# A change to a kernel

A Trainium2 kernel in Tile. Each change is traced through the code before it is run; then its result is given, and at the end why.

## The inputs

From the reference program:

~~~python
D_MODEL = 1024
BATCH = 1
SEQ = 1024
DEPTH = 1
DEC_BATCH = 8
DEC_SEQ = 8
PAST_LEN = 2048
PAGE_SIZE = 128
N_HEADS = 8
QK_NOPE = 64
QK_ROPE = 32
V_DIM = 64
Q_LORA = 256
KV_LORA = 256
MLA_WIDTH = N_HEADS * V_DIM
ATTN_SCALE = 1.0 / math.sqrt(QK_NOPE + QK_ROPE)
ROPE_BASE = 10000.0
Q_BLOCK = 128
LRU_WIDTH = 512
LRU_BLOCKS = 8
LRU_BLOCK = LRU_WIDTH // LRU_BLOCKS
CONV_W = 4
LRU_C = 8.0
EPS = 1e-6
IN_WIDTHS = (Q_LORA, KV_LORA, QK_ROPE, MLA_WIDTH, LRU_WIDTH, LRU_WIDTH, D_MODEL, D_MODEL)
IN_COLS = sum(IN_WIDTHS)
kernel_name = 'hybrid_mla_rglru_decode_step'
~~~

The reference program's inputs, by name, type and shape:

~~~text
x_prompt: float32 [1, 1024, 1024]
x_sample: float32 [8, 8, 1024]
c_prompt: float32 [1, 1024]
c_sample: float32 [8, 1024]
cache_ckv: float32 [1, 160, 128, 256]
cache_kpe: float32 [1, 160, 128, 32]
state_conv: float32 [1, 8, 3, 512]
state_lru: float32 [1, 8, 512]
page_table: int32 [8, 16]
ada_w: float32 [1, 1024, 3072]
ada_b: float32 [1, 3072]
norm_w: float32 [1, 1024]
w_in: float32 [1, 1024, 4128]
q_norm_w: float32 [1, 256]
kv_norm_w: float32 [1, 256]
w_uq: float32 [1, 256, 8, 96]
w_uk: float32 [1, 256, 8, 64]
w_uv: float32 [1, 256, 8, 64]
conv_w: float32 [1, 4, 512]
conv_b: float32 [1, 512]
lru_wa: float32 [1, 8, 64, 64]
lru_ba: float32 [1, 512]
lru_wx: float32 [1, 8, 64, 64]
lru_bx: float32 [1, 512]
lru_lambda: float32 [1, 512]
w_oa: float32 [1, 512, 1024]
w_ob: float32 [1, 512, 1024]
w_out: float32 [1, 1024, 1024]
final_norm_w: float32 [1024]
~~~

## The kernel

This version passes the check below. Parts that the changes do not touch are left out, as marked.

~~~python
import math
from contextlib import ExitStack
import concourse.bass as bass
import concourse.tile as tile
from concourse import bass_utils, mybir
from concourse._compat import with_exitstack
from concourse.masks import make_identity
F32 = mybir.dt.float32
F32R = mybir.dt.float32r
BF16 = mybir.dt.bfloat16
I32 = mybir.dt.int32
AF = mybir.ActivationFunctionType
OP = mybir.AluOpType
AX = mybir.AxisListType
PSUM = bass.MemoryType.PSUM
P = 128
D = 1024
NP = 1024
NB, NT = 8, 8
NS = NB * NT
N = NP + NS
KC = D // P
H = 8
PAGES = 16
EPS = 1e-6
SCALE = 1.0 / math.sqrt(96.0)
NEG = -1e30
GRP = [(0, 364), (364, 362), (726, 362)]
NU = 3 + NP + NB * 11
NC = NU - 3
CGRP = [(0, 372), (372, 370), (742, 370)]
V_BSH, V_BSC, V_NW, V_QW, V_CW, V_CB, V_BA, V_BX, V_LAM, V_H0, V_ST = 0, 8, 16, 24, 26, 42, 46, 50, 54, 58, 90
V_ALL = V_ST + 4 * 24
C_SEL, C_SELP, C_SELS, C_SUB, C_ALL = 0, 16, 144, 208, 209
@with_exitstack
def trunk_step(ctx: ExitStack, tc: tile.TileContext, a, o):
    nc = tc.nc
    V, S, G, T = nc.vector, nc.scalar, nc.gpsimd, nc.tensor
    PACE = 7.1
    def f(ap):
        return ap.bitcast(F32)
    def split(hi, lo, src):
        S.copy(hi, src)
        V.tensor_tensor(lo, src, f(hi), OP.subtract)
    clk = [0.0]
    def cost(out):
        return max(0.03, 4.18e-4 * math.prod(out.shape[1:]))
    def mm(out, lhs, rhs, start, stop):
        clk[0] += cost(out)
        T.matmul(out, lhs, rhs, start=start, stop=stop)
    def tp(out, x, eye):
        clk[0] += cost(out)
        T.transpose(out, x, eye)
    def mm4(out, lhs, rhs, start, stop, beside=1):
        clk[0] += 4 * cost(out) / beside
        T.matmul(out, lhs, rhs, start=start, stop=stop)
    def mm3(out, lhs, rhs, start, stop):
        clk[0] += 3 * cost(out)
        T.matmul(out, lhs[0], rhs[0], start=start, stop=False)
        T.matmul(out, lhs[0], rhs[1], start=False, stop=False)
        T.matmul(out, lhs[1], rhs[0], start=False, stop=stop)
    def pool(stack, name, bufs=1, **kw):
        return stack.enter_context(tc.tile_pool(name=name, bufs=bufs, reuse_waits="tile", **kw))
    const = pool(ctx, "const")
    state = pool(ctx, "state", 4)
    dram = ctx.enter_context(tc.tile_pool(name="dram", bufs=1, space=bass.MemoryType.DRAM))
    g_dram = dram.tile([20, P, N], F32, name="g_dram")
    vec = const.tile([P, V_ALL], F32, name="vec")
    cst = const.tile([P, C_ALL], F32, name="cst")
    sgs = const.tile([P, D], F32, name="sgs")
# ... lines 71 to 74 left out
    ident = const.tile([P, P], F32, name="ident")
    make_identity(nc, ident)
    ident_b = const.tile([P, P], BF16, name="ident_b")
    V.tensor_copy(ident_b, ident)
    ident_r = const.tile([P, P], F32R, name="ident_r")
    V.tensor_copy(ident_r, ident)
    mneg = const.tile([P, P], BF16, name="mneg")
    V.memset(mneg, 0.0)
    G.affine_select(mneg, mneg, pattern=[[-1, P]], compare_op=OP.is_ge, fill=NEG, base=0, channel_multiplier=1)
    nhalf = const.tile([P, 1], F32, name="nhalf")
    V.memset(nhalf, -0.5)
    epst = const.tile([P, 1], F32, name="epst")
    V.memset(epst, EPS)
    ats = const.tile([P, 4, NS], F32, name="ats")
    def rms_pow(out, ss, width, tmp):
        n = out.shape[0]
        G.tensor_scalar(tmp, ss, 1.0 / width, EPS, OP.mult, OP.add)
        G.tensor_tensor(out, tmp, nhalf[:n], OP.pow)
    w_u0 = [state.tile([P, KC, P], F32R, name=f"wu{x}", tag="L") for x in "hl"]
    L = {c: state.tile([P, NU], F32, name=f"L{c}", tag="L") for c in (2, 3)}
    with ExitStack() as px_:
        hp = pool(px_, "hp", side="right")
        rk = hp.tile([P, 9, 64], F32, name="rk")
        kvw = hp.tile([P, 256], F32, name="kvw")
        sc = hp.tile([P, KC, 32], F32, name="sc")
        hs = hp.tile([P, KC, NS], F32, name="hs")
        wp_ctx = ExitStack()
        wp = pool(wp_ctx, "wp", 2, side="right")
        hh = [hp.tile([P, N], F32R, name=f"hh{k}") for k in range(KC)]
        hl = [hp.tile([P, N], F32R, name=f"hl{k}") for k in range(KC)]
        def weights(src, halves=(0, 1), w=None):
            w = w or [wp.tile([P, KC, P], F32R, name=f"w{x}") for x in ("hi", "lo")]
            for j in halves:
                raw = wp.tile([P, 512], F32, name="wraw", bufs=3)
                raw = raw.rearrange("p (k j) -> p k j", k=KC // 2)
                nc.sync.dma_start(raw, src[:, 4 * j:4 * j + 4])
                split(w[0][:, 4 * j:4 * j + 4], w[1][:, 4 * j:4 * j + 4], raw)
            return w
        def u_evac(c, ps, g):
            s, n = GRP[g]
            m = min(n, NP - s)
            S.copy(L[c][:, 3 + s:3 + s + m], ps[:, :m])
            if m < n:
                S.copy(L[c][:, 3 + NP:].rearrange("p (b t) -> p b t", b=NB)[:, :, 3:],
                       ps[:, m:n].rearrange("p (b t) -> p b t", b=NB))
        with ExitStack() as pb, tc.manual_schedule(engines={mybir.EngineType.PE}):
            p1 = pool(pb, "p1", 2)
            pj = pool(pb, "pj1", 4, space=PSUM)
            pt = pool(pb, "pt1", 2, space=PSUM)
            px = pool(pb, "px1", 2, space=PSUM)
            S.activation(sc, cT, AF.Sigmoid)
            V.tensor_tensor(sc, sc, cT, OP.mult)
            lam = vec[:, V_LAM:V_LAM + 4]
            sp = const.tile([P, 8], F32, name="sp")
            sw = const.tile([P, 6, 4], F32, name="sw")
            V.tensor_scalar(sw[:, 0], lam, -1.0, None, OP.mult)
            V.tensor_tensor(sw[:, 1], sw[:, 0], lam, OP.min)
            S.activation(sw[:, 2], sw[:, 1], AF.Exp)
            V.tensor_scalar(sw[:, 3], sw[:, 2], 2.0, None, OP.add)
            V.reciprocal(sw[:, 3], sw[:, 3])
            V.tensor_tensor(sw[:, 3], sw[:, 3], sw[:, 2], OP.mult)
            V.tensor_tensor(sw[:, 4], sw[:, 3], sw[:, 3], OP.mult)
            V.tensor_scalar(sw[:, 5], sw[:, 4], 1.0 / 19, None, OP.mult)
            for n in range(8, 0, -1):
                V.scalar_tensor_tensor(sw[:, 5], sw[:, 5], 1.0 / (2 * n + 1), sw[:, 4], OP.add, OP.mult)
            V.scalar_tensor_tensor(sw[:, 5], sw[:, 5], 1.0, sw[:, 3], OP.add, OP.mult)
# ... lines 141 to 144 left out
            bsc1 = p1.tile([P, 8], F32, name="bsc1", bufs=1)
            V.tensor_scalar(bsc1, vec[:, V_BSC:V_BSC + 8], 1.0, None, OP.add)
            aff = p1.tile([P, KC, 2, 16], F32, name="aff", bufs=1)
            xT = p1.tile([P, KC, N], F32, name="xT", bufs=1)
            def ada_load(k):
                aw = p1.tile([P, KC, 256], F32, name="aw", bufs=3)
                nc.sync.dma_start(aw, a["ada_ss"][k])
                return aw
            def ada_sum(aw):
                ps = px.tile([P, 256], F32, name="pada", tag="px")
                for j in range(KC):
                    t = j % 4
                    T.matmul(ps[32 * t:32 * t + 32, :], sc[:, j, :], aw[:, j, :], start=j < 4, stop=j >= 4)
                sa = p1.tile([P, 256], F32, name="sa")
                S.copy(sa, ps)
                return sa
            def ada_turn(k, sa):
                ps = px.tile([P, 2, 4, 32], F32, name="padt", tag="px")
                for j in range(2):
                    T.transpose(ps[:, j].rearrange("p t c -> p (t c)"), sa[:, j * P:(j + 1) * P], ident)
                s = p1.tile([P, 2, 9], F32, name="ads")
                V.tensor_reduce(s, ps.rearrange("p j t c -> p j c t")[:, :, 0:9, :], AX.X, OP.add)
                V.tensor_scalar(aff[:, k, 0, 0:9], s[:, 0, :], vec[:, V_BSH + k:V_BSH + k + 1], None, OP.add)
                V.tensor_scalar(aff[:, k, 1, 0:9], s[:, 1, :], bsc1[:, k:k + 1], vec[:, V_NW + k:V_NW + k + 1],
                                OP.add, OP.mult)
            xs = {}
            def x_load(i):
                n = P if i < 8 else NS
                if i == 6:
                    xs[6] = p1.tile([P, KC, 256], F32, name="aw", bufs=3).rearrange("p a b -> p (a b)")
                    xs[6], xs[7] = xs[6][:, :D], xs[6][:, D:]
                elif i != 7:
                    xs[i] = p1.tile([P, D], F32, name="x", bufs=6)
                nc.sync.dma_start(xs[i][:n], a["xp"][i * P:(i + 1) * P] if i < 8 else a["xs"])
            def x_norm(i):
                n, x = P if i < 8 else NS, xs[i]
                st = p1.tile([P, 4], F32, name="st", bufs=4)
                S.activation(L[3][:n, :D], x[:n], AF.Square, accum_out=st[:n, 0:1])
                rms_pow(st[:n, 2:3], st[:n, 0:1], D, st[:n, 1:2])
                G.tensor_scalar(L[2][:n, i % 2 * P:i % 2 * P + P], ident[:n], 0.0, st[:n, 2:3], OP.mult, OP.add)
            xps = {}
            def x_turn(i):
                n, x = P if i < 8 else NS, xs[i]
                for j in range(2):
                    ps, tag = ((pt, "pt"), (pj, "pj"), (pj, "pj"))[(2 * i + j) % 3]
                    ps = xps[i, j] = ps.tile([P, 4, P], F32, name="pxt", tag=tag)
                    for k in range(4):
                        T.transpose(ps[:, k, :n], x[:n, (4 * j + k) * P:(4 * j + k + 1) * P], ident[:n, :n])
            def x_scale(i):
                n = P if i < 8 else NS
                ps = px.tile([P, P], F32, name="prr", tag="px")
                T.transpose(ps[:, :n], L[2][:n, i % 2 * P:i % 2 * P + P], ident[:n, :n])
                rr = L[2][:, 2 * P + i % 2 * P:2 * P + i % 2 * P + n]
                S.copy(rr, ps[:, :n])
                for j in range(2):
                    V.tensor_tensor(xT[:, 4 * j:4 * j + 4, i * P:i * P + n], xps[i, j][:, :, :n],
                                    rr.rearrange("p t -> p () t").to_broadcast((P, 4, n)), OP.mult)
            def h_part(k, s, n):
                h = L[2 + k % 2][:, :N]
                m = min(s + n, NP)
                G.tensor_scalar(h[:, s:m], xT[:, k, s:m], aff[:, k, 1, 0:1], aff[:, k, 0, 0:1], OP.mult, OP.add)
                if s + n > NP:
                    h3 = hs[:, k].rearrange("p (b t) -> p b t", b=NB)
                    V.tensor_tensor(h3, xT[:, k, NP:].rearrange("p (b t) -> p b t", b=NB),
                                    aff[:, k, 1, 1:9].rearrange("p b -> p b ()").to_broadcast((P, NB, NT)), OP.mult)
                    V.tensor_tensor(h3, h3, aff[:, k, 0, 1:9].rearrange("p b -> p b ()").to_broadcast((P, NB, NT)),
                                    OP.add)
                    split(hh[k][:, NP:], hl[k][:, NP:], hs[:, k])
                split(hh[k][:, s:m], hl[k][:, s:m], h[:, s:m])
            pu = {}
            def u_part(k, c, g):
                s, n = GRP[g]
                if k == 0:
                    pu[c, g] = (pj if g < 2 else pt).tile([P, 512], F32, name=f"pu{c}{g}", tag="pj" if g < 2 else "pt")
                mm3(pu[c, g][:, :n], [w[:, k, :] for w in u01[c]], [hh[k][:, s:s + n], hl[k][:, s:s + n]],
                    k == 0, k == KC - 1)
            for i in range(8):
                x_load(i)
            for i in range(10):
                if i < 9:
                    x_norm(i)
                    x_turn(i)
                if i > 0:
                    x_scale(i - 1)
                if i == 0:
                    x_load(8)
                if i == 2:
                    aw = ada_load(0)
                if i == 3:
                    u01 = [weights(a["w_in"][c], (0,), (w_u0, None)[c]) for c in range(2)]
                    aw1 = ada_load(1)
                if i == 5:
                    sa = ada_sum(aw)
                if i == 6:
                    ada_turn(0, sa)
            aw = ada_load(2)
            h_part(0, *GRP[0])
            h_part(0, *GRP[1])
            h_part(0, *GRP[2])
            sa = ada_sum(aw1)
            for k in range(KC):
                if 0 < k and k + 2 < KC:
                    aw = ada_load(k + 2)
                if k == 0:
                    for c in range(2):
                        weights(a["w_in"][c], (1,), u01[c])
                if k == 3:
                    w_u2 = weights(a["w_in"][2])
                for g in range(3):
                    for c in range(2):
                        u_part(k, c, g)
                    if k + 1 < KC and g == 0:
                        ada_turn(k + 1, sa)
                        for j in range(3):
                            h_part(k + 1, *GRP[j])
                    if k + 2 < KC and g == 1:
                        sa = ada_sum(aw)
            for c in range(2):
                L[c] = state.tile([P, NU], F32, name=f"L{c}", tag="L")
                for g in range(3):
                    u_evac(c, pu[c, g], g)
        pj = pool(px_, "pj", 3, space=PSUM)
        pc = pool(px_, "pc", 5, space=PSUM)
        def bank(name, dtype=F32, shape=(P, 512)):
            return pc.tile(list(shape), dtype, name=name, tag="pc")
        def project(w, done, groups=GRP, beside=()):
            for g, (s, n) in enumerate(groups):
                ps = pj.tile([P, 512], F32, name="pj", tag="pj")
                for k in range(KC):
                    mm3(ps[:, :n], [x[:, k, :] for x in w], [hh[k][:, s:s + n], hl[k][:, s:s + n]],
                        k == 0, k == KC - 1)
                    if k == KC - 1:
                        done(g, s, n, ps)
                    yield
                next(beside, None)
        def gate_sums(k, q):
            aw = wp.tile([P, 512], F32, name="wraw", bufs=3)
            nc.sync.dma_start(aw.rearrange("p (k j) -> p k j", k=4), a["ada_g"][k, :, 4 * q:4 * q + 4])
            yield
            ps = pj.tile([P, P], F32, name="pada", tag="pj")
            for t in range(4):
                mm(ps[32 * t:32 * t + 32, :], sc[:, 4 * q + t, :], aw[:, P * t:P * t + P], start=True, stop=True)
            to = sgs[:, P * k:P * k + P]
            if q == 0:
                V.tensor_copy(to, ps)
            else:
                V.tensor_tensor(to, to, ps, OP.add)
            if k == 7 and q == 1:
                nc.sync.dma_start(sgs[9:10], a["gate_b"])
        def spill(c):
            def done(g, s, n, ps):
                ev = cc.tile([P, 364], F32, name="ev", bufs=2)
                (S.copy if g == 1 else V.tensor_copy)(ev[:, :n], ps[:, :n])
                nc.sync.dma_start(g_dram[c, :, s:s + n], ev[:, :n])
            return done
        def gate_lru(c):
            def done(g, s, n, ps):
                U = L[c]
                sg = cc.tile([P, 364], F32, name="ev", bufs=2)
                S.activation(sg[:, :n], ps[:, :n], AF.Tanh, scale=0.5)
                V.scalar_tensor_tensor(sg[:, :n], sg[:, :n], 1.0, ps[:, :n], OP.add, OP.mult)
                m = min(n, NP - s)
                V.scalar_tensor_tensor(U[:, s:s + m], sg[:, :m], 0.5, U[:, s:s + m], OP.mult, OP.mult)
                if m < n:
                    V.scalar_tensor_tensor(U[:, NP:N].rearrange("p (b t) -> p b t", b=NB),
                                           sg[:, m:n].rearrange("p (b t) -> p b t", b=NB), 0.5,
                                           U[:, NP + 3:NU].rearrange("p (b t) -> p b t", b=NB)[:, :, :8],
                                           OP.mult, OP.mult)
            return done
        tiles = [(c, lambda g, s, n, ps, c=c: u_evac(c, ps, g)) for c in (2, 3)]
# ... lines 315 to 317 left out
        def dense():
            w[0] = w_u2
            def beside(n):
                w[n + 1] = weights(a["w_in"][tiles[n + 1][0] if n + 1 < len(tiles) else 8])
                m = n - 2
                sums = gate_sums(m // 2, m % 2) if 0 <= m < 16 else iter(())
                next(sums, None)
                yield
                next(sums, None)
                yield
            for n, (_, done) in enumerate(tiles):
                yield from project(w[n], done, GRP, beside(n))
        dense_ = dense()
        STEP = 0.46
        def fill(us):
            n = math.ceil(us / STEP)
            for _ in range(n):
                next(dense_, None)
        with ExitStack() as pd:
            cc = pool(pd, "cc", side="right")
            smask = cc.tile([P, NB, 64], BF16, name="smask")
            nc.gpsimd.dma_start(smask, a["smask"])
            isel = cc.tile([P, P], BF16, name="isel")
            V.memset(isel, 0.0)
            V.tensor_copy(isel[0:64, 0:64], ident[0:64, 0:64])
            nc.sync.dma_start(rk, a["ropek"])
            nc.sync.dma_start(kvw, a["kvw"].to_broadcast((P, 256)))
            pt = cc.tile([P, NB], I32, name="pt")
            nc.sync.dma_start(pt, a["pt"])
            idx = cc.tile([P, 5, NB], I32, name="idx")
            V.tensor_scalar(idx[:, 4, :], pt, 8.0, cst[:, C_SUB:C_SUB + 1], OP.mult, OP.add)
            for j in range(4):
                V.tensor_scalar(idx[:, j, :], idx[:, 4, :], 4.0, float(j), OP.mult, OP.add)
            cnew = cc.tile([NS, 512], F32R, name="cnew")
            knew = cc.tile([NS, 64], F32R, name="knew")
            ctn = cc.tile([P, 2, 2, NS], F32R, name="ctn")
            ktn = cc.tile([P, NS], F32R, name="ktn")
            V.memset(f(ktn[64:128]), 0.0)
            qa = cc.tile([P, 2, H, NS], F32, name="qa")
            qr = cc.tile([P, H, NS], F32, name="qr")
            ol = cc.tile([P, 2, H, NS], F32, name="ol")
            kpn = []
            def kv_finish(i, m, ps, tmp_pool, ck_pool):
                tk = slice(i * P, i * P + m)
                sq = tmp_pool.tile([P, 256], F32, name="kvsq")
                st = tmp_pool.tile([P, 4], F32, name="kst", bufs=2)
                S.activation(sq[:m], ps[:m, :256], AF.Square, accum_out=st[:m, 0:1])
                rms_pow(st[:m, 2:3], st[:m, 0:1], 256, st[:m, 1:2])
                ck = ck_pool.tile([P, 256], F32, name="ck", bufs=1 if i == 7 else 2)
                kn = kpn[i // 4][:, i % 4, :] if i < 8 else tmp_pool.tile([P, 64], F32, name="kn")
                V.scalar_tensor_tensor(ck[:m], ps[:m, :256], st[:m, 2:3], kvw[:m], OP.mult, OP.mult)
                kp = tmp_pool.tile([P, 64], F32, name="kp", bufs=2)
# ... lines 370 to 378 left out
            def sample_queries(kq):
                ps = bank("pkvq")
                raws = {}
                for j in range(3):
                    raws[j] = kq.tile([P, 544], F32, name="kqr", bufs=3)
                    nc.sync.dma_start(raws[j], a["w_kvq"][j])
                yield 5.0
                for k in range(KC):
                    for j in range(k + 2, k + 3 if 0 < k < KC - 2 else 0):
                        raws[j] = kq.tile([P, 544], F32, name="kqr", bufs=3)
# ... lines 389 to 393 left out
                for q in range(2):
                    wq.append(kq.tile([P, 4, 2, P], F32, name=f"wq{q}"))
                    nc.sync.dma_start(wq[q], a["w_uq"][4 * q:4 * q + 4].rearrange("h p j c -> p h j c"))
                for j in range(2):
                    wk.append(kq.tile([64, H, P], F32, name=f"wk{j}"))
# ... lines 399 to 402 left out
                ql_ = kq.tile([NS, 256], F32, name="ql_")
                sq = kq.tile([P, 256], F32, name="kvsq")
                st = kq.tile([P, 4], F32, name="kst", bufs=2)
                S.copy(ql_, ps[NS:, :256])
                S.activation(sq[:NS], ql_, AF.Square, accum_out=st[:NS, 0:1])
                rms_pow(st[:NS, 2:3], st[:NS, 0:1], 256, st[:NS, 1:2])
                V.tensor_scalar(sq[:NS], ql_, st[:NS, 2:3], None, OP.mult)
                yield 7.0
                pt_ = bank("pkt", F32, (P, 2, P))
                for j in range(2):
                    tp(pt_[:, j, :NS], ck[:NS, j * P:(j + 1) * P], ident[:NS, :NS])
                split(ctn[:, 0], ctn[:, 1], pt_[:, 0:2, :NS])
                pk = bank("pkn", F32R, (P, P))
# ... lines 416 to 418 left out
                qln = kq.tile([P, 2, NS], F32, name="qln")
                for j in range(2):
                    tp(pt_[:, j, :NS], sq[:NS, j * P:(j + 1) * P], ident[:NS, :NS])
                    V.tensor_scalar(qln[:, j], pt_[:, j, :NS], vec[:, V_QW + j:V_QW + j + 1], None, OP.mult)
                yield 3.0
# ... lines 424 to 429 left out
                t1 = kq.tile([P, 2, 4, 32], F32, name="qt1")
                qt = kq.tile([P, 4, P], F32, name="qt")
# ... lines 432 to 437 left out
                qn = kq.tile([64, 2, 4, NS], F32, name="qn")
                ps = bank("pqa", F32, (P, 4, 2, NS))
                for h in range(4):
                    tp(ps[:, h].rearrange("p q t -> p (q t)"), qt[:, h, :], ident)
                ps = ps.rearrange("p h q t -> p q h t")
                S.copy(qn, ps[0:64])
# ... lines 444 to 452 left out
            def recurrence(p2):
                for c in range(4):
                    U = L[c]
# ... lines 456 to 459 left out
                    cv = p2.tile([P, 9, 3], F32, name="cv", bufs=2)
# ... lines 461 to 464 left out
                    uc = p2.tile([P, NU], F32, name="uc", bufs=2)
# ... lines 466 to 469 left out
                    for q in range(2):
                        raw = p2.tile([P, P], F32, name="gwr", bufs=2)
                        nc.sync.dma_start(raw, a["gate_w"][q, c])
                        w = [p2.tile([P, P], F32R, name=f"gw{x}", bufs=4) for x in "hl"]
# ... lines 474 to 476 left out
                    r = p2.tile([P, NU], F32, name="r")
                    gi = p2.tile([P, NU], F32, name="gi")
                    for s, n in CGRP:
                        uh = p2.tile([P, 372], F32R, name="uh", bufs=2)
                        ul = p2.tile([P, 372], F32R, name="ul", bufs=2)
# ... lines 482 to 490 left out
                    G.tensor_tensor(b, b, uc[:, :NC], OP.mult)
                    S.activation(uc[:, :NC], aa, AF.Square)
                    V.scalar_tensor_tensor(th, uc[:, :NC], 1.0, th, OP.add, OP.mult)
                    S.activation(th, th, AF.Sqrt)
# ... lines 495 to 498 left out
                    lo_ = p2.tile([P, 9], F32, name="lo", bufs=2)
# ... lines 500 to 503 left out
            def interleave(*streams):
                at, live = [0.0] * len(streams), list(streams)
                while any(live):
                    for i, x in enumerate(live):
                        if x and at[i] <= clk[0]:
                            wait = next(x, None)
                            if wait is None:
# ... lines 511 to 517 left out
            with ExitStack() as pq:
                kq = pool(pq, "kq")
                p2 = pool(pq, "p2")
                interleave(recurrence(p2), sample_queries(kq))
            with ExitStack() as pq:
                p4 = pool(pq, "p4")
                qp = [p4.tile([P, 2, 2, H, NT], F32R, name=f"qp{i}") for i in range(2)]
                for x in qp:
# ... lines 526 to 529 left out
                KEY = (0, 2, 1, 3)
# ... lines 531 to 533 left out
                def fetch(b, j):
                    if j == 0:
                        qab = p4.tile([P, 2, 2, H, NT], F32R, name="qab", bufs=2)
# ... lines 537 to 542 left out
                        kr = p4.tile([P, 16, 32], F32, name="kr", bufs=2)
                        nc.gpsimd.indirect_dma_start(kr.rearrange("p k r -> p (k r)"), None, kpe_rows,
                                                     bass.IndirectOffsetOnAxis(ap=idx[:, 4, b:b + 1], axis=0))
                        batch[b] = (qab, qpb, kr, p4.tile([64, 32], F32, name="sst", bufs=2), [])
# ... lines 547 to 549 left out
                    raw = p4.tile([P, 4, 256], F32, name="raw", bufs=2)
                    nc.gpsimd.indirect_dma_start(raw.rearrange("p k r -> p (k r)"), None, ckv_rows,
                                                 bass.IndirectOffsetOnAxis(ap=idx[:, j, b:b + 1], axis=0))
                    nat = p4.tile([P, 2, 4, 256], F32R, name="nat", bufs=2)
                    G.tensor_scalar(nat[:, 0], raw, 1.0, 0.0, OP.mult, OP.add)
                    V.tensor_tensor(nat[:, 1], raw, f(nat[:, 0]), OP.subtract)
                    kn = p4.tile([P, 4, 2, 32], F32R, name="skn", bufs=2)
                    split(kn[:, :, 0, :], kn[:, :, 1, :], kr[:, 4 * j:4 * j + 4])
                    return nat, kn
                def turn_keys(j, got):
# ... lines 560 to 563 left out
                    for i in range(2):
                        for r in range(2):
# ... lines 566 to 568 left out
                            t_ = p4.tile([P, 512], F32R, name="tt", bufs=6)
# ... lines 570 to 574 left out
                    kt_ = p4.tile([P, 256], F32R, name="skt", bufs=2)
                    S.copy(kt_, f(pt_).rearrange("p a b -> p (a b)"))
                    return tt, kt_
                def attend(b, j, got, turned):
# ... lines 579 to 590 left out
                    tmp = p4.tile([64, 512], F32, name="stmp")
                    S.copy(tmp[:, :n], ps[64:128, :n])
                    pr = p4.tile([64, 512], F32, name="spr", bufs=2)
                    V.tensor_tensor_reduce(pr[:, :n], ps[0:64, :n], tmp[:, :n], 1.0, NEG, OP.add, OP.max,
                                           accum_out=st[:, j:j + 1])
                    V.tensor_scalar(st[:, 16 + j:17 + j], st[:, j:j + 1], -SCALE, None, OP.mult)
                    S.activation(pr[:, :n], pr[:, :n], AF.Exp, bias=st[:, 16 + j:17 + j], scale=SCALE,
                                 accum_out=st[:, 8 + j:9 + j])
                    yield 3.0
                    m = P if j < 4 else NS
                    pt_ = bank("ptp", F32, (P, 4, 64))
                    for k in range(nt):
                        tp(pt_[:m, k, :], pr[:, k * P:k * P + m], ident[:64, :64])
                    pT = p4.tile([P, 4, P], F32R, name="spt", bufs=2)
                    split(pT[:m, :nt, :64], pT[:m, :nt, 64:], pt_[:m, :nt])
# ... lines 606 to 611 left out
                    t1 = p4.tile([64, 256], F32, name="so1")
                    S.copy(t1, po[64:128, :256])
                    oj = p4.tile([64, 256], F32, name="soj", bufs=6)
# ... lines 615 to 625 left out
                    acc = p4.tile([64, 256], F32, name="sacc")
# ... lines 627 to 631 left out
                    for i in range(2):
                        tp(pt_[:, i, :], acc[:, i * P:i * P + P], ident[:64, :64])
                    for i in range(2):
                        V.tensor_copy(bt(ol[:, i], b), pt_[:, i, :].rearrange("p (h t) -> p h t", h=H))
                def sample_attention():
# ... lines 637 to 640 left out
                    def advance():
                        for x in live:
                            if x[0] <= clk[0]:
                                wait = next(x[1], None)
                                if wait is None:
                                    live.remove(x)
                                else:
                                    x[0] = clk[0] + wait
                                return True
                        return False
                    for n, (b, j) in enumerate(todo):
# ... lines 652 to 660 left out
                        advance()
                        while clk[0] < begun + (PACE if j < 4 else PACE / 2) or len(live) > 2:
                            if not advance():
                                yield
# ... lines 665 to 671 left out
            with ExitStack() as pq:
                p5 = pool(pq, "p5")
                ols = [p5.tile([P, 2, H, NS], F32R, name=f"ols{x}") for x in "hl"]
                split(ols[0], ols[1], ol)
                wvs = []
                for q in range(2):
                    raw = p5.tile([P, 2, 256], F32, name="swvr", bufs=2)
                    nc.sync.dma_start(raw, a["w_uv"][q])
                    wvs.append([p5.tile([P, 2, 256], F32R, name=f"swv{x}{q}") for x in "hl"])
# ... lines 681 to 694 left out
        slab_ctx = ExitStack()
        slab = pool(slab_ctx, "slab")
        ct = [[slab.tile([P, N], F32R, name=f"ct{x}{j}", tag="lat", bufs=8) for x in "hl"] for j in range(2)]
        ql = [[slab.tile([P, N], F32R, name=f"ql{x}{j}", tag="lat", bufs=8) for x in "hl"] for j in range(2)]
        csr = slab.tile([P, NP], F32, name="csr")
        sq1 = slab.tile([P, NP], F32, name="sq1", tag="keys", bufs=2)
        keys = [slab.tile([P, 2, N], F32R, name=f"keys{i}", tag="keys", bufs=2)[:, :, :NP] for i in range(2)]
        qbuf, qs, wq, wv, cks, k0 = [], {}, {}, {}, {}, []
        HALF = [(0, 512), (512, 512)]
        def load_split(src, shape, name):
            n = math.prod(shape)
            raw = slab.tile([P, 512], F32, name=name + "r", tag="wr")
            nc.sync.dma_start(raw[:, :n], src)
            hi = slab.tile([P] + shape, F32R, name=name + "h")
            lo = slab.tile([P] + shape, F32R, name=name + "l")
            split(hi.rearrange("p a b -> p (a b)"), lo.rearrange("p a b -> p (a b)"), raw[:, :n])
            return hi, lo
        def make_keys(pr, acc):
            w = load_split(a["w_uk"][pr], [2, P], "wk")
            for g in range(2):
                tk = slice(g * 512, g * 512 + 512)
                ps = acc("pk")
                for j in range(2):
                    mm3(ps, [x[:, j, :] for x in w], (ct[j][0][:, tk], ct[j][1][:, tk]), j == 0, j == 1)
                for e in range(2):
                    kt = keys[(2 * pr + e) % 3]
                    split(kt[0:64, 0, tk], kt[0:64, 1, tk], ps[64 * e:64 * e + 64, :])
                yield
        def make_query(h, tmp, acc):
            w = wq.pop(h) if h in wq else load_split(a["w_uq"][h], [2, P], "wq")
            for g, (s, n) in enumerate(HALF):
# ... lines 726 to 729 left out
                t = tmp.tile([P, 512], F32, name="qt", bufs=2)
                V.tensor_tensor(t, ps, csr[:, s:s + n], OP.mult)
                if h == 0 and g < 1:
                    split(q[:, 0], q[:, 1], t)
                else:
# ... lines 735 to 737 left out
        def latent_turn(i, acc):
            tk = slice(i * P, i * P + P)
            pt_ = acc("pkt")
            for j in range(2):
                T.transpose(pt_[:, j * P:j * P + P], cks[i][:, j * P:(j + 1) * P], ident)
            for j in range(2):
                split(ct[j][0][:, tk], ct[j][1][:, tk], pt_[:, j * P:j * P + P])
        def rotary_keys(g, acc):
            tk = slice(g * 512, g * 512 + 512)
            ps = acc("kT")
            for q in range(4):
                T.transpose(ps[:64, q * P:(q + 1) * P], kpn[g][:, q, :], ident)
            split(keys[0][64:128, 0, tk], keys[0][64:128, 1, tk], ps[:64])
        with ExitStack() as pq:
            sqs = {(j, g): (csr if j == 0 else sq1)[:, s:s + n] for g, (s, n) in enumerate(HALF) for j in range(2)}
            def q_latent(j):
                def done(g, s, n, ps):
                    qw = vec[:, V_QW + j:V_QW + j + 1]
                    S.activation(ql[j][0][:, s:s + n], ps[:, :n], AF.Copy, scale=qw)
                    V.scalar_tensor_tensor(ql[j][1][:, s:s + n], ps[:, :n], qw, f(ql[j][0][:, s:s + n]),
                                           OP.mult, OP.subtract)
                    S.activation(sqs[j, g], ps, AF.Square)
                return done
            ws = [w[len(tiles)], weights(a["w_in"][9])]
            pkv = pool(pq, "pkv")
            wkv = []
            def kv_weights(k, tmp, raw):
                nc.sync.dma_start(raw, a["w_kvq"][k, :, 256:])
                w = [tmp.tile([P, 288], F32R, name=f"kv{x}{k}") for x in "hl"]
                split(w[0], w[1], raw)
                wkv.append(w)
            for k in range(KC - 1):
                kv_weights(k, pkv, wp.tile([P, 512], F32, name="wraw", bufs=3)[:, :288])
# ... lines 771 to 773 left out
            wp_ctx.close()
            p6 = pool(pq, "p6")
            kpn += [x.tile([P, 4, 64], F32, name=f"kpn{i}") for i, x in enumerate((p6, slab))]
            ones = p6.tile([P, P], F32, name="ones")
            V.memset(ones, 1.0)
            kv_weights(KC - 1, p6, p6.tile([P, 288], F32, name="kvr"))
            def query_tables(g):
                s, n = HALF[g]
                ps = bank("qss")
                G.tensor_tensor(sqs[0, g], sqs[0, g], sqs[1, g], OP.add)
                T.matmul(ps, ones, sqs[0, g], start=True, stop=True)
                rq = p6.tile([P, 512], F32, name="rq")
                S.activation(rq, ps, AF.Sqrt, bias=epst, scale=1.0 / 256)
                V.reciprocal(rq, rq)
                rt = p6.tile([P, 512], F32, name="rt")
                nc.sync.dma_start(rt, a["ropeq"][:, s:s + n])
                V.scalar_tensor_tensor(csr[:, s:s + n], rt, SCALE, rq, OP.mult, OP.mult)
            k0[:] = [make_keys(0, lambda name: k0[1](name)), bank]
            for i in range(8):
# ... lines 793 to 807 left out
                if i == 6:
                    next(k0[0])
    attn_pool = pool(ctx, "attn", 4, side="right")
    at = [attn_pool.tile([P, N], F32, name=f"at{j}", tag="at") for j in range(4)]
    for j in range(4):
        G.tensor_copy(at[j][:, NP:], ats[:, j])
    with ExitStack() as pc:
        p3 = pool(pc, "p3")
        ps_j = pc.enter_context(tc.tile_pool(name="ps_j", bufs=2, space=PSUM))
        ps_t = pc.enter_context(tc.tile_pool(name="ps_t", bufs=2, space=PSUM))
        ps_s = pc.enter_context(tc.tile_pool(name="ps_s", bufs=2, space=PSUM))
        keys.append(p3.tile([P, 2, NP], F32R, name="keys2"))
        qbuf += [p3.tile([P, 2, 512], F32R, name=f"q{i}") for i in range(3)]
        diag = [p3.tile([P, 2, 256], F32R, name=f"diag{i}") for i in range(2)]
        start = [0]
        def acc(name):
            start[0] += 1
            if start[0] < 10 and start[0] % 2 == 0:
                return ps_t.tile([P, 512], F32, name=name, tag="tr")
            return ps_j.tile([P, 512], F32, name=name, tag="pj")
        vals = {}
        def make_value(q, i):
# ... lines 830 to 836 left out
            v = p3.tile([P, 2, 2, P], F32R, name="v", bufs=10)
# ... lines 838 to 842 left out
        def scores(h, qb):
# ... lines 844 to 849 left out
            ps = ps_s.tile([P, 2, 512], F32, name="sc", tag="sc")
# ... lines 851 to 856 left out
            mx = p3.tile([P, 4], F32, name="mx", bufs=6)
            V.tensor_reduce(mx[:, 1:2], ps[:, :nch, :used], AX.XY, OP.max, negate=True)
            pr = p3.tile([P, 512 * nch], F32, name=f"pr{nch}", bufs=4)
            S.activation(pr[:, :w].rearrange("p (a b) -> p a b", a=nch), ps[:, :nch, :used], AF.Exp,
                         bias=mx[:, 1:2], accum_out=mx[:, 2:3])
            V.reciprocal(mx[:, 3:4], mx[:, 2:3])
            G.tensor_scalar(pr[:, :w], pr[:, :w], mx[:, 3:4], 0.0, OP.mult, OP.add)
            probs[h, qb] = pr
        turned = {}
        def turn(h, g, j):
            pT = [p3.tile([P, 2, 256], F32R, name=f"pt{x}", bufs=6) for x in "hl"]
            pr = [probs[h, 2 * g + i] for i in range(2)]
            ps = ps_t.tile([P, 2, 2, P], F32, name="ptr", tag="tr")
            for k in range(2):
                for i in range(2):
                    if not (j == g and k == 1 and i == 0):
                        kc = 2 * j + k
                        T.transpose(ps[:, k, i, :], pr[i][:, kc * P:(kc + 1) * P], ident)
            if j < g:
                split(pT[0], pT[1], ps.rearrange("p k i q -> p k (i q)"))
# ... lines 877 to 881 left out
        def weigh(h, g):
            e = h % 2
            po = ps_j.tile([P, 512], F32, name="po", tag="pj")
            dg = diag[units.index((h, g)) % 2]
            for k in range(2 * g + 2):
# ... lines 887 to 889 left out
                T.matmul(po[:, :256], st, mv[1], start=False, stop=k == 2 * g + 1)
                if k % 2 and k < 2 * g + 1:
                    yield
            hr, lr = (slice(0, 64), slice(64, 128)) if e == 0 else (slice(64, 128), slice(0, 64))
            tmp = p3.tile([P, 256], F32, name="at_", bufs=1)
# ... lines 895 to 897 left out
        def values(q, ks):
            for k in ks:
                make_value(q, k)
                yield
        def side(h, g):
            r = []
            if h + 1 < H and g == 0:
                side.q = make_query(h + 1, p3, acc)
                side.k = make_keys((h + 1) // 2, acc)
            if h + 1 < H:
                if g == 0 or g == (2 if h + 2 < H else 1):
                    r.append(side.q)
                if h % 2 and g < 2:
                    r.append(side.k)
            if (h == 0 or h == 4) and g < 3:
                r += [values(h // 4, [2 * g + 2]), values(h // 4, [2 * g + 3])]
            if h == 3 and g == 3:
                r += [values(1, [0]), values(1, [1])]
            return r
        units = [(h, g if h + 1 < H else 3 - g) for h in range(H) for g in range(4)]
        def score(n, i):
            if n < len(units):
                h, g = units[n]
                scores(h, 2 * g + i)
            yield
        if True:
# ... lines 924 to 950 left out
            for _ in prev:
                pass
    pm = pool(ctx, "pm", side="right")
    part = [pm.tile([P, NP + 2 * NS], F32, name=f"part{c}", tag=f"mg{c}") for c in range(KC)]
    merged, msample = {}, {}
    lru = [[slab.tile([P, N], F32R, name=f"lru{x}{j}", tag="lat", bufs=8) for x in "hl"] for j in range(4)]
    for j in range(4):
        for s, n in GRP:
            split(*[x[:, s:s + n] for x in (*lru[j], L[j])])
    wo = {}
    def out_weights(k, hi, lo):
        wo[k] = (hi, lo)
        for j in range(2):
            js = slice(512 * j, 512 * j + 512)
            raw = slab.tile([P, 512], F32, name="oraw", tag=("wvh", "wr", "wvl")[(2 * k + j) % 3 if k > 3 else 0])
            nc.sync.dma_start(raw, a["w_out"][k * P:(k + 1) * P, js])
            split(hi[:, js], lo[:, js], raw)
            yield
    with ExitStack() as pe, tc.manual_schedule(engines={mybir.EngineType.PE}):
        py = pool(pe, "py", 2)
        ps_y = pool(pe, "ps_y", 8, space=PSUM)
        att = [slab.tile([P, 2, N], F32R, name=f"att{j}", tag="keys", bufs=2) for j in range(2)]
        att += [py.tile([P, 2, N], F32R, name=f"att{j}", bufs=1) for j in (2, 3)]
        att = [(x[:, 0], x[:, 1]) for x in att]
        def branch(src, c, xs, g_at):
            raw = slab.tile([P, 512], F32, name="yraw", tag=("wr", "wvl")[c % 2]).rearrange("p (k j) -> p k j", k=4)
            nc.sync.dma_start(raw, src[c])
            w = state.tile([P, 2, 4, P], F32R, name="yw", tag="L")
            split(w[:, 0], w[:, 1], raw)
            sg = state.tile([P, N], F32, name="sg", tag="L")
            nc.sync.dma_start(sg, g_dram[g_at + c])
            S.activation(sg, sg, AF.Tanh, scale=0.5)
            for g, (s, n) in enumerate(GRP):
                ps = ps_y.tile([P, 512], F32, name="py", tag="py")
                for k in range(4):
                    mm3(ps[:, :n], (w[:, 0, k, :], w[:, 1, k, :]), [x[:, s:s + n] for x in xs[k]], k == 0, k == 3)
                yield slice(s, s + n), n, ps, sg
        def gate_a(j):
            for s, n in GRP:
                ga = py.tile([P, 364], F32, name="ga")
                nc.sync.dma_start(ga[:, :n], g_dram[j, :, s:s + n])
                gs = py.tile([P, 364], F32, name="gs")
                S.activation(gs[:, :n], ga[:, :n], AF.Tanh, scale=0.5)
                V.scalar_tensor_tensor(ga[:, :n], gs[:, :n], 1.0, ga[:, :n], OP.add, OP.mult)
                V.scalar_tensor_tensor(at[j][:, s:s + n], ga[:, :n], 0.5, at[j][:, s:s + n], OP.mult, OP.mult)
            split(att[j][0], att[j][1], at[j])
# ... lines 997 to 1001 left out
        HALF_ = [slice(0, 512), slice(512, 1024)]
        gate = [slab.tile([P, D], F32, name="gate", tag="csr"), attn_pool.tile([P, N], F32, name="gate_s", tag="at")]
        sg_ = []
        def gate_split():
            sg_[:] = [attn_pool.tile([P, N], F32R, name=f"sg{x}", tag="at") for x in "hl"]
            sel = attn_pool.tile([P, N], F32R, name="sel", tag="at")[:, :C_SUB]
            V.tensor_copy(sel, cst[:, :C_SUB])
            split(sg_[0][:, :D], sg_[1][:, :D], sgs)
            sg_.append(sel)
        def gates():
            for j, c0 in enumerate((C_SELP, C_SELS)):
                for js in HALF_:
                    ps = ps_y.tile([P, 512], F32, name="pgb", tag="py")
                    m = P if j == 0 else NS
                    for i in range(2):
                        mm(ps[:m], sg_[2][:, c0:c0 + m], sg_[i][:, js], i == 0, i == 1)
                    S.copy(gate[j][:m, js], ps[:m])
        for c in range(KC):
# ... lines 1020 to 1023 left out
            if c % 2 == 0:
                ow = out_weights(c // 2, *[slab.tile([P, N], F32R, name=f"wo{x}{c // 2}", tag="lat", bufs=8)[:, :D]
# ... lines 1026 to 1028 left out
            for tk, n, ps, sg in branch(a["w_oa"], c, att, 4):
                t = py.tile([P, 364], F32, name="yt", bufs=3)
# ... lines 1031 to 1033 left out
            mg = pm.tile([P, NP + 2 * NS], F32R, name=f"mgh{c}", tag=f"mg{c}")
            merged[c] = [mg[:, :NP], pm.tile([P, NP], F32R, name=f"mgl{c}")]
# ... lines 1036 to 1044 left out
    with ExitStack() as pe, tc.manual_schedule(engines={mybir.EngineType.PE}):
        po_ = pool(pe, "po")
        ps_o = pool(pe, "ps_out", 8, space=PSUM)
        for k in range(4, 6):
            w = slab.tile([P, 2, N], F32R, name=f"wo{k}", tag="keys", bufs=2)
            for _ in out_weights(k, w[:, 0, :D], w[:, 1, :D]):
                pass
        for k in range(6, 8):
            for _ in out_weights(k, *[po_.tile([P, D], F32R, name=f"wo{x}{k}") for x in "hl"]):
                pass
        gain = po_.tile([P, D], F32, name="gain")
        nc.sync.dma_start(gain, a["gain"].to_broadcast((P, D)))
        def out_tiles(tiles, cuts, last=False):
            size = {i: P if i < 8 else NS for i in tiles}
            xs = {}
            for i in tiles:
                xs[i] = attn_pool.tile([P, N], F32, name="xo", tag="at")
                nc.sync.dma_start(xs[i][:size[i], :D], a["xp"][i * P:(i + 1) * P] if i < 8 else a["xs"])
            ps = {(i, js.start): ps_o.tile([P, 512], F32, name="pout", tag="po") for i in tiles for js in cuts}
            order = [(k, i, js) for k in range(KC) for i in tiles for js in cuts]
# ... lines 1065 to 1075 left out
            for i in tiles:
                m, x = size[i], xs[i]
                st = const.tile([P, 8], F32, name="ost", bufs=2)
                for c, js in enumerate(cuts):
                    n = js.stop - js.start
                    t = state.tile([P, 512], F32, name="ot", tag="L")
# ... lines 1082 to 1086 left out
                    V.tensor_tensor(x[:m, js], x[:m, js], t[:m, :n], OP.add)
                    S.activation(t[:m, :n], x[:m, js], AF.Square, accum_out=st[:m, 4 + c:5 + c])
                    if last:
                        G.tensor_tensor(x[:m, js], x[:m, js], gain[:m, js], OP.mult)
# ... lines 1091 to 1105 left out
_OUTS = {"y": (N, D), "ckv": (N, 256), "kpe": (N, 32), "conv": (P, 4, 9, 3), "lru": (P, 4, 9)}
def _layout(i):
    import numpy as np
    c = np.ascontiguousarray
    i = {k: np.asarray(v) for k, v in i.items()}
    r = {"xp": c(i["x_prompt"][0]), "xs": c(i["x_sample"].reshape(NS, D)),
         "cache_ckv": c(i["cache_ckv"][0]), "cache_kpe": c(i["cache_kpe"][0])}
    cT = np.zeros((P, KC, 32), np.float32)
    cT[:, :, 0:1] = i["c_prompt"].reshape(1, KC, P).transpose(2, 1, 0)
    cT[:, :, 1:9] = i["c_sample"].reshape(NB, KC, P).transpose(2, 1, 0)
    r["cT"] = cT
    r["pt"] = c(np.repeat(i["page_table"].T, 8, axis=0))
    per = lambda v: v.reshape(-1, P).T
    vec = np.zeros((P, V_ALL), np.float32)
# ... lines 1120 to 1123 left out
    for at, name in ((V_CB, "conv_b"), (V_BA, "lru_ba"), (V_BX, "lru_bx"), (V_LAM, "lru_lambda")):
# ... lines 1125 to 1133 left out
    r["kvw"] = c(i["kv_norm_w"])
    w_in = i["w_in"][0]
    order = np.r_[1056:1568, 1568:2080, 0:256, 544:1056, 2080:3104, 3104:4128]
    r["w_in"] = c(w_in[:, order].reshape(KC, P, 30, P).transpose(2, 1, 0, 3))
    swap = np.r_[16:32, 0:16]
    r["w_kvq"] = c(w_in[:, :544].reshape(KC, P, 544))
    uq = i["w_uq"][0]
    uq = np.concatenate([uq, uq[:, :, 64 + swap]], 2).reshape(2, P, H, P)
# ... lines 1142 to 1156 left out
    pos = np.r_[np.arange(NP), 2048 + np.tile(np.arange(NT), NB)].astype(np.float32)
# ... lines 1158 to 1182 left out
def kernel(**inputs):
# ... lines 1184 to 1187 left out
    a = {k: nc.dram_tensor(k, v.shape, mybir.dt.from_np(v.dtype), kind="ExternalInput").ap() for k, v in arrays.items()}
    o = {k: nc.dram_tensor("out_" + k, v, F32, kind="ExternalOutput").ap() for k, v in _OUTS.items()}
# ... lines 1190 to 1202 left out
~~~

## The check

Each version is built for the chip and then run in the instruction-level simulator with its race detector on. The run must end, and the outputs must be finite and agree with the reference within bounds. A version can fail by a data race, a semaphore race, a deadlock, NaN or inf, wrong values, a read of memory that it has not written, or a refusal by the build. The simulator fills memory that was never written with NaN and refuses most reads of bytes that still belong to an earlier tile. Tile gives a tile its slot at its first write; tiles of one tag take their slots in the order in which the code first writes them, while other ready work may be reordered; a deadlock over slots is found when the kernel is built. The race detector takes semaphore waits and drains, with what follows from them, as order. Queue order serves between TensorE's matmuls and transposes, except in the row-tile case below; on another engine it does not order a compute instruction's write after an earlier compute instruction's read, whatever the distance. It also counts as data races, when nothing orders them, two engines on one PSUM bank and 32-partition quadrant, reads included; two matmuls from different row tiles of one tiling mode into one bank and quadrant; and two Pool instructions in which different Q7 cores both read or both write the same 16 partitions, the cores being counted from each operand's start partition. A wait on an engine's compute instruction covers its earlier compute instructions. Most reads of SBUF or PSUM bytes last written under another tensor's name are refused, padding included.

## Change 1, to the kernel above

~~~diff
--- before.py
+++ after.py
@@ -119,7 +119,7 @@
                        ps[:, m:n].rearrange("p (b t) -> p b t", b=NB))
         with ExitStack() as pb, tc.manual_schedule(engines={mybir.EngineType.PE}):
             p1 = pool(pb, "p1", 2)
-            pj = pool(pb, "pj1", 4, space=PSUM)
+            pj = pool(pb, "pj1", 2, space=PSUM)
             pt = pool(pb, "pt1", 2, space=PSUM)
             px = pool(pb, "px1", 2, space=PSUM)
             S.activation(sc, cT, AF.Sigmoid)
@@ -174,27 +174,33 @@
                     xs[6] = p1.tile([P, KC, 256], F32, name="aw", bufs=3).rearrange("p a b -> p (a b)")
                     xs[6], xs[7] = xs[6][:, :D], xs[6][:, D:]
                 elif i != 7:
-                    xs[i] = p1.tile([P, D], F32, name="x", bufs=6)
+                    xs[i] = p1.tile([P, D], F32, name="x", bufs=5)
                 nc.sync.dma_start(xs[i][:n], a["xp"][i * P:(i + 1) * P] if i < 8 else a["xs"])
             def x_norm(i):
                 n, x = P if i < 8 else NS, xs[i]
                 st = p1.tile([P, 4], F32, name="st", bufs=4)
-                S.activation(L[3][:n, :D], x[:n], AF.Square, accum_out=st[:n, 0:1])
+                if i < 8:
+                    sq = xT[:, :, i * P:i * P + P]
+                    S.activation(sq, x.rearrange("p (k t) -> p k t", k=KC), AF.Square, accum_out=st[:, 0:1])
+                else:
+                    sq = p1.tile([P, D], F32, name="x", bufs=5)
+                    S.activation(sq[:n], x[:n], AF.Square, accum_out=st[:n, 0:1])
                 rms_pow(st[:n, 2:3], st[:n, 0:1], D, st[:n, 1:2])
-                G.tensor_scalar(L[2][:n, i % 2 * P:i % 2 * P + P], ident[:n], 0.0, st[:n, 2:3], OP.mult, OP.add)
-            xps = {}
+                rb[i] = p1.tile([P, P], F32, name="rb")
+                G.tensor_scalar(rb[i][:n], ident[:n], 0.0, st[:n, 2:3], OP.mult, OP.add)
+            xps, rb = {}, {}
             def x_turn(i):
                 n, x = P if i < 8 else NS, xs[i]
                 for j in range(2):
-                    ps, tag = ((pt, "pt"), (pj, "pj"), (pj, "pj"))[(2 * i + j) % 3]
+                    ps, tag = (pt, "pt") if i > 5 or i % 2 else (pj, "pj1")
                     ps = xps[i, j] = ps.tile([P, 4, P], F32, name="pxt", tag=tag)
                     for k in range(4):
                         T.transpose(ps[:, k, :n], x[:n, (4 * j + k) * P:(4 * j + k + 1) * P], ident[:n, :n])
             def x_scale(i):
                 n = P if i < 8 else NS
                 ps = px.tile([P, P], F32, name="prr", tag="px")
-                T.transpose(ps[:, :n], L[2][:n, i % 2 * P:i % 2 * P + P], ident[:n, :n])
-                rr = L[2][:, 2 * P + i % 2 * P:2 * P + i % 2 * P + n]
+                T.transpose(ps[:, :n], rb[i][:n], ident[:n, :n])
+                rr = p1.tile([P, P], F32, name="rr")[:, :n]
                 S.copy(rr, ps[:, :n])
                 for j in range(2):
                     V.tensor_tensor(xT[:, 4 * j:4 * j + 4, i * P:i * P + n], xps[i, j][:, :, :n],
@@ -215,44 +221,70 @@
             def u_part(k, c, g):
                 s, n = GRP[g]
                 if k == 0:
-                    pu[c, g] = (pj if g < 2 else pt).tile([P, 512], F32, name=f"pu{c}{g}", tag="pj" if g < 2 else "pt")
+                    pu[c, g] = (pj if g < 2 else pt).tile([P, 512], F32, name=f"pu{c}{g}", tag=("pj0", "pj1", "pt")[g])
                 mm3(pu[c, g][:, :n], [w[:, k, :] for w in u01[c]], [hh[k][:, s:s + n], hl[k][:, s:s + n]],
                     k == 0, k == KC - 1)
-            for i in range(8):
+            for i in range(3):
                 x_load(i)
-            for i in range(10):
+            aw = ada_load(0)
+            u01 = [weights(a["w_in"][c], (0,), (w_u0, None)[c]) for c in range(2)]
+            x_load(3)
+            x_load(4)
+            def x_step(i):
                 if i < 9:
                     x_norm(i)
                     x_turn(i)
                 if i > 0:
                     x_scale(i - 1)
-                if i == 0:
-                    x_load(8)
-                if i == 2:
-                    aw = ada_load(0)
-                if i == 3:
-                    u01 = [weights(a["w_in"][c], (0,), (w_u0, None)[c]) for c in range(2)]
-                    aw1 = ada_load(1)
-                if i == 5:
-                    sa = ada_sum(aw)
-                if i == 6:
-                    ada_turn(0, sa)
-            aw = ada_load(2)
+            def u_parts(k, g):
+                for c in range(2):
+                    u_part(k, c, g)
+            x_step(0)
+            x_load(5)
+            aw1 = ada_load(1)
+            x_step(1)
+            for i in range(6, 9):
+                x_load(i)
+            x_step(2)
+            sa = ada_sum(aw)
+            aw2 = ada_load(2)
+            x_step(3)
+            ada_turn(0, sa)
             h_part(0, *GRP[0])
+            x_step(4)
+            u_parts(0, 0)
+            x_step(5)
+            x_step(6)
             h_part(0, *GRP[1])
+            sa = ada_sum(aw1)
+            u_parts(0, 1)
+            x_step(7)
+            ada_turn(1, sa)
+            h_part(1, *GRP[0])
+            h_part(1, *GRP[1])
+            x_step(8)
+            u_parts(1, 0)
+            x_step(9)
             h_part(0, *GRP[2])
-            sa = ada_sum(aw1)
-            for k in range(KC):
-                if 0 < k and k + 2 < KC:
+            u_parts(1, 1)
+            h_part(1, *GRP[2])
+            for c in range(2):
+                weights(a["w_in"][c], (1,), u01[c])
+            sa = ada_sum(aw2)
+            u_parts(0, 2)
+            ada_turn(2, sa)
+            for j in range(3):
+                h_part(2, *GRP[j])
+            aw = ada_load(3)
+            u_parts(1, 2)
+            sa = ada_sum(aw)
+            for k in range(2, KC):
+                if k + 2 < KC:
                     aw = ada_load(k + 2)
-                if k == 0:
-                    for c in range(2):
-                        weights(a["w_in"][c], (1,), u01[c])
                 if k == 3:
                     w_u2 = weights(a["w_in"][2])
                 for g in range(3):
-                    for c in range(2):
-                        u_part(k, c, g)
+                    u_parts(k, g)
                     if k + 1 < KC and g == 0:
                         ada_turn(k + 1, sa)
                         for j in range(3):
~~~

### Trace

1. Hunks in order.
- `pool(pb, "pj1", 2, space=PSUM)`: default slots per tag go from 4 to 2; the pool's tags become "pj0" and "pj1".
- `x_load`: tag "x" goes from 6 to 5 slots of 4 KiB.
- `x_norm`: the Square scratch moves from `L[3]` to `xT[:, :, i*P:i*P+P]`, or for i = 8 to a new tile of tag "x"; the diagonal moves from `L[2]` to `rb[i]` (tag "rb", 2 slots).
- `x_turn`: tag is "pt" if `i > 5 or i % 2`, else "pj1".
- `x_scale`: reads `rb[i]`; `rr` becomes a p1 tile with 2 slots.
- `u_part`: tags "pj0", "pj1", "pt" for g = 0, 1, 2.
- The main loop becomes `x_step` calls interleaved with loads, `ada_*`, `h_part` and `u_parts`.

2. PSUM count. Pool pj holds "pj0" × 2 and "pj1" × 2, pt holds "pt" × 2, px holds "px" × 2. Each tile is at most 2 KiB per partition (`[P, 4, P]` F32 is 2048 bytes), one bank. The sum is 8 banks, the limit. It fits.

3. SBUF in p1: tag "x" falls by 4 KiB, "rb" adds 2 × 512 bytes and "rr" adds 2 × 512 bytes. The net is 2 KiB less, so space closes.

4. Data coverage of `h_part`. `h_part(0, *GRP[0])` reads xT columns 0 to 363, tiles 0 to 2; it stands after `x_step(3)`, whose `x_scale(i - 1)` writes tile 2. `h_part(0, *GRP[1])` reads 364 to 725, tiles 2 to 5; it stands after `x_step(6)`, which scales 5. Both `GRP[2]` parts stand after `x_step(9)`, which scales 8. `aff` for k = 0 and 1 is written by `ada_turn(0, sa)` and `ada_turn(1, sa)` before use. The reads are of written, final data.

5. Is the Square scratch in xT a hazard? It is written by ScalarE for tile i and later overwritten by VectorE in `x_scale(i)`, which stands behind it in code. It is the same tile, so Tile tracks the write-after-write, and the value chain accum → `rb` → transpose → `rr` → multiply also orders them. For i = 8 the scratch is its own "x" tile, written only on `[:n]` and never read. Closed.

6. The "aw" slots (3). Write order: `ada_load(0)`, `ada_load(1)`, the x6/x7 buffer, `ada_load(2)`, `ada_load(3)`. The fourth takes the slot of the first, which `sa = ada_sum(aw)` ahead of it has read. The fifth takes that of `aw1`, read by `ada_sum(aw1)` earlier. `ada_load(4)` takes the x6/x7 buffer, last read by `x_turn(7)`. No cycle here.

7. The "x" slots (5). Order: 0, 1, 2, 3, 4, 5, 8, scratch. Tile 5 takes slot of 0, freed by `x_norm(0)` and `x_turn(0)` in `x_step(0)`, which precedes `x_load(5)`. Tile 8 takes the slot of 1, freed in `x_step(1)`. The scratch takes that of 2, freed in `x_step(2)`. Closed.

8. Are the "pt" and "pj1" slots enough for the transposes? `with ... tc.manual_schedule(engines={mybir.EngineType.PE})` encloses this block, so TensorE instructions are taken to keep the order in which the code gives them. Each `x_turn(i)` first-writes two tiles of one tag, both slots of it. They are last read by the two VectorE multiplies in `x_scale(i)`.
- x_step(0): `x_turn(0)` takes pj1 × 2.
- x_step(1): `x_turn(1)` takes pt × 2; then `x_scale(0)` frees pj1.
- x_step(2): `x_turn(2)` takes pj1 × 2; `x_scale(1)` frees pt.
- x_step(3): `x_turn(3)` takes pt; `x_scale(2)` frees pj1.
- x_step(4): `x_turn(4)` takes pj1; `x_scale(3)` frees pt.
- x_step(5): `x_turn(5)` takes pt (5 is odd); `x_scale(4)` frees pj1.
- x_step(6): `i > 5` selects pt again for `x_turn(6)`. Both pt slots still hold `xps[5, 0]` and `xps[5, 1]`.

9. Who frees those two? In `x_step`, `x_turn(i)` comes before `x_scale(i - 1)`. The freeing instruction is `V.tensor_tensor(xT[...], xps[i, j][:, :, :n], rr...)` with i = 5. It reads `rr`, written by `S.copy(rr, ps[:, :n])`, which reads `ps`, written by `T.transpose(ps[:, :n], rb[i][:n], ident[:n, :n])` in `x_scale(5)`. That transpose is a TensorE instruction placed after the eight transposes of `x_turn(6)`.
So the first transpose of `x_turn(6)` waits for a pt slot; the slot waits for the VectorE multiply of tile 5; the multiply waits for the `prr` transpose of tile 5; that transpose stands behind the blocked one in TensorE's order. This is a cycle.

10. Could another release break it? The pj1 slots are free then (tile 4 was scaled in x_step(5)), but tag "pt" in pool pt cannot take them. Could one of the two pt slots be free at x_step(6)? Both halves of tile 5 need the same `rr`, so neither is. Could the scheduler lift the `prr` transpose ahead? It would need freedom in TensorE's order, which `manual_schedule` for PE takes away; the ordinary reordering of ready work applies to other engines.

11. Did the old rotation avoid this? It used three tags in turn over 4 + 2 slots: tile 5 has sequence numbers 10 and 11, giving pj and pj; tile 6 has 12 and 13, giving pt and pj. Two consecutive tiles needed at most 2 of pt and 3 of pj, so a turn always found slots before the previous scale. The new rule alternates only up to i = 5, and 5 → 6, 6 → 7 and 7 → 8 all collide on pt. The same cycle would recur at `x_turn(7)` and `x_turn(8)`.

12. Remaining places. `u_parts(0, 0)` uses fresh pj0 slots. `u_parts(0, 1)` takes pj1 after tile 4 was scaled. `u_parts(0, 2)` takes pt after `x_step(9)`. `u_parts(1, g)` at k = 1 uses weights half 0 (k 0 to 3), loaded early; half 1 is loaded ahead of k = 4. For k = 2 to 7 the loop repeats the earlier pattern, with `ada_turn(3, sa)` at k = 2 on the sum of `ada_load(3)`. No fault there.

13. Weighing. Values, coverage, space and the other tags close. The one fault is the pt cycle at `x_turn(6)`, certain for TensorE in code order. It is a slot deadlock, found while the kernel is built, before any run could show something else. The remaining doubt is only that the manual order of TensorE might be looser than its name says. The forecast is a deadlock.

Verdict before the run: it deadlocks (chance of passing: 6 in 100).

### Result

The version deadlocked.

~~~text
DeadlockException: Deadlock detected!
Tile pxt_356 (needed by I-357, InstMatmult from kernel.py::198) is waiting for a slot of tag 'pt' of pool 'pt1' (bufs=2); all of that tag's slots are held by pxt_334, pxt_339.
Tile rb_398 (needed by I-399, InstTensorScalarPtr from kernel.py::190) is waiting for a slot of tag 'rb' (without tag= or offset=, a tile's tag is its name) of pool 'p1' (bufs=2); all of that tag's slots are held by rb_332, rb_354.
Tile aw_531 (needed by I-532, InstDMACopy from kernel.py::151) is waiting for a slot of tag 'aw' (without tag= or offset=, a tile's tag is its name) of pool 'p1' (bufs=3); all of that tag's slots are held by aw_202, aw_226, aw_264.
Tile whi_929 (needed by I-933, InstTensorCopy from kernel.py::43) is waiting for a slot of tag 'whi' (without tag= or offset=, a tile's tag is its name) of pool 'wp' (bufs=2); all of that tag's slots are held by whi_174, whi_603.
Tile wraw_1170 (needed by I-1171, InstDMACopy from kernel.py::110) is waiting for a slot of tag 'wraw' (without tag= or offset=, a tile's tag is its name) of pool 'wp' (bufs=3); all of that tag's slots are held by wraw_1166, wraw_931, wraw_935.
If the tiles on a line above must be live at the same time, raise bufs= for their tag or give some of them another tag.
  line 1222, in kernel: with tile.TileContext(nc) as tc:
~~~

## Trying a fix

Steps 8 to 10 of the trace found this: pxt_356 is the first tile of `x_turn(6)`, and pxt_334 and pxt_339 are tile 5's halves on 'pt'. From step 6 on, `x_scale(i - 1)` must precede `x_turn(i)`; moving tile 6 to "pj1" would block `u_parts(0, 1)`.

~~~diff
--- before.py
+++ after.py
@@ -234,6 +234,9 @@
                 if i < 9:
                     x_norm(i)
+                if i > 5:
+                    x_scale(i - 1)
+                if i < 9:
                     x_turn(i)
-                if i > 0:
+                if 0 < i < 6:
                     x_scale(i - 1)
             def u_parts(k, g):
~~~

For tiles 6, 7 and 8 the `prr` transpose and both multiplies of the previous tile now precede the new transposes, so "pt" is free in time. Steps 0 to 5 keep their alternation. No tile or slot is added; "rb" still needs no more than two slots, and `x_scale(8)` runs once, in step 9. The "px", "aw" and "pj1" orders recount without a cycle. A value or race fault behind the deadlock remains possible but unlikely. Chance of passing: 85 in 100.

The patched version passed the check.

The run confirms that the deadlock is gone, without another fault behind it; the patched version was not run on a chip. The patch cures the fault and gives up only the lead of `x_turn(i)` over `x_scale(i - 1)` for tiles 6 to 8. "must precede" is too strong for steps 6 and 7: tile 6 could use "pj1" if `x_step(7)` stood ahead of `u_parts(0, 1)`; tile 8 would still need `x_scale(7)` first.

## Why change 1 failed

A tag's slots are reused only once their tiles are released; that comes from the message. That TensorE keeps the code's order comes from `manual_schedule` for PE. The original kernel was protected by its pt, pj, pj rotation: two consecutive tiles held at most two "pt" and three "pj", of two and four slots. The waits on `rb`, `aw`, `whi` and `wraw` were consequences: the patch leaves those tags' slot counts alone, and they are gone.

On a chip. The build stops while the instructions are being ordered, so no program exists and nothing reaches a chip.

The trace in hindsight. Steps 8 to 10 decided it. The message bears them out on the slots. The message does not name the order of TensorE, which step 13 doubted and which was read from the name `manual_schedule`; the patch, which changes only the order of the code and passes, bears it out.

Step 11 is false in "It used three tags in turn": there were two tags, "pt" and "pj", in a three-place rotation; its slot counts are right.

Step 11 also says that the cycle would recur at `x_turn(7)` and `x_turn(8)`. That holds for the order of the failing version. In the patched version all three turns still take "pt", but each follows the scale of the tile before it.

To carry over. When a change alters tags, slot counts or the order of the code under a manually ordered engine, walk each tag's slots across consecutive trips and check that no instruction of that engine on which a slot's release depends is placed behind that engine's write that needs the slot.
